# Hybrid layer: gated linear recurrence, windowed attention, merge and gated FFN

A Trainium2 kernel in raw Bass, and a series of changes to it. Each change is traced through the code, then its result is given.

The kernel runs a layer over two halves of 512 tokens: a convolved and gated linear recurrence, chunked attention with a bias and sinks, a gated merge, and then a gated feed-forward stage. Weights arrive in a ring of four slots; GpSimd splits each block into `w_hi` and `w_lo`, and the tensor engine multiplies the split parts into PSUM banks, raising `blocks_done` once per block. The scalar engine evaluates activations and writes the high parts of the split activations. The vector engine does the element-wise work, the scan and the low parts. Each engine has its own instruction stream, and only named semaphore counts order them, with `J = j + KR * h` numbering the recurrent tiles across both halves.

## The inputs

The reference program's inputs, by name, type and shape:

~~~text
x: float32 [1, 1024, 1024]
norm_pre_mix: float32 [1, 1024]
w_in: float32 [1, 1024, 6144]
conv_w: float32 [1, 4, 1280]
conv_b: float32 [1, 1280]
w_rg: float32 [1, 16, 80, 80]
b_rg: float32 [1, 1280]
w_ig: float32 [1, 16, 80, 80]
b_ig: float32 [1, 1280]
lru_lambda: float32 [1, 1280]
attn_sinks: float32 [1, 16]
w_lru_br: float32 [1, 1280, 1024]
w_attn_br: float32 [1, 1024, 1024]
b_gate: float32 [1, 2048]
w_out: float32 [1, 1024, 1024]
norm_post_mix: float32 [1, 1024]
norm_pre_ffn: float32 [1, 1024]
w_ffn_gate: float32 [1, 1024, 2816]
w_ffn_up: float32 [1, 1024, 2816]
w_ffn_down: float32 [1, 2816, 1024]
norm_post_ffn: float32 [1, 1024]
~~~

## The kernel

This version passes the check below. Parts that the changes do not touch are left out, as marked.

~~~python
from contextlib import ExitStack
import numpy as np
import concourse.bass as bass
from concourse import mybir
F32 = mybir.dt.float32
F32R = mybir.dt.float32r
ACT = mybir.ActivationFunctionType
ALU = mybir.AluOpType
AX_X = mybir.AxisListType.X
P = 128
D = 1024
KD = D // P
SEQ = 1024
T = 512
HALVES = SEQ // T
D_RNN = 1280
KR = D_RNN // P
N_BLK = 16
BLK = D_RNN // N_BLK
TAPS = 4
HEADS, KV_HEADS, HD = 16, 4, 64
GRP = HEADS // KV_HEADS
D_KV = KV_HEADS * HD
PAIRS = KV_HEADS // 2
CH = 64
NCH = T // CH
D_FF = 2816
KF = D_FF // P
EPS = 1e-6
LRU_C = 8.0
MASKED = -1e30
RING = 4
CAP = 4 * P
UNIT = [4, 4]
GATE = [3, 3]
L_HEAD = UNIT + UNIT
L_STEP = UNIT + GATE + UNIT
L_TAIL = [3, 3, 2, 2]
V_BLOCKS = [4, 4, 4, 4]
KV = UNIT + UNIT + V_BLOCKS
A_STEP = [2, 2, 2, 2] + [3, 3, 2, 2]
B_STEP = UNIT + UNIT
F_STEP = UNIT + UNIT
DOWN = [4, 4, 4, 4, 3, 3]
MIX_STAGES = [("head", L_HEAD, 2), ("step", L_STEP, KR - 2), ("tail", L_TAIL, 1), ("kv", KV, 1),
              ("q", UNIT, KD), ("a", A_STEP, KD), ("b", B_STEP, KD), ("o", UNIT, KD)]
FFN_STAGES = [("f", F_STEP, KF), ("d", DOWN, KD)]
# ... lines 48 to 53 left out
BASE = []
# ... lines 55 to 61 left out
N_BLOCKS = _n
PARAMS = {}
# ... lines 64 to 69 left out
N_PARAMS = _at
HALVED = PARAMS["b_rg"]
def build(nc, x_d, par_d, alibi_d, eye_d, w_d, x1_d, out_d):
    with ExitStack() as ctx:
# ... lines 74 to 81 left out
        def sem(name):
            return ctx.enter_context(nc.semaphore(name))
# ... lines 84 to 130 left out
        v_lo = at("v_lo", [P, NCH + 1, D_KV], F32R)
        f_hi = at("f_hi", [P, KF, T], F32R, reg_b)
        f_lo = at("f_lo", [P, KF, T], F32R, reg_b + 4 * KF * T)
        assert reg_b + 8 * KF * T <= cursor[0]
        assert sbuf0 + cursor[0] <= nc.sbuf_usable_end, (sbuf0 + cursor[0], nc.sbuf_usable_end)
        ps = ctx.enter_context(nc.psum_tensor("ps", [P, 8, 512], F32))
        BK_STAT = 3
        BK_S, BK_PT, BK_PV = 2, 4, 6
        w_loaded = [sem(f"w_loaded{i}") for i in range(RING)]
        par_loaded, x0_loaded = sem("par_loaded"), sem("x0_loaded")
        alibi_loaded = sem("alibi_loaded")
        xs_loaded = [sem(f"xs_loaded{i}") for i in range(2)]
        x1_stored, out_stored = sem("x1_stored"), sem("out_stored")
        w_hi_made, w_lo_made = sem("w_hi_made"), sem("w_lo_made")
        blocks_done = sem("blocks_done")
        prep_act, prep_dve, zeroed = sem("prep_act"), sem("prep_dve"), sem("zeroed")
        squared, summed, stat_mm, dev_made, rstd_made = (
            sem("squared"), sem("summed"), sem("stat_mm"), sem("dev_made"), sem("rstd_made"))
        normed, h_hi_made, h_lo_made = sem("normed"), sem("h_hi_made"), sem("h_lo_made")
        u_ctx, u_copied, tap0, taps, uc_hi_made, uc_lo_made, pad_zeroed = (
            sem("u_ctx"), sem("u_copied"), sem("tap0"), sem("taps"), sem("uc_hi_made"),
            sem("uc_lo_made"), sem("pad_zeroed"))
        r_made, i_made, th_made, th1_made, root_made, a_made, gelu_made, lru_hi_made = (
            sem("r_made"), sem("i_made"), sem("th_made"), sem("th1_made"), sem("root_made"),
            sem("a_made"), sem("gelu_made"), sem("lru_hi_made"))
        iu_made, recip_made, amp_made, b_made, scanned, h_kept, lru_made, lru_lo_made = (
            sem("iu_made"), sem("recip_made"), sem("amp_made"), sem("b_made"), sem("scanned"),
            sem("h_kept"), sem("lru_made"), sem("lru_lo_made"))
        kept_hi, kept_lo = sem("kept_hi"), sem("kept_lo")
        k_hi_made, k_lo_made, v_hi_made, v_lo_made = (
            sem("k_hi_made"), sem("k_lo_made"), sem("v_hi_made"), sem("v_lo_made"))
        q_hi_made, q_lo_made = sem("q_hi_made"), sem("q_lo_made")
        qk_done, biased, maxed, exped, probed, pt_done, pt_hi_made, pt_lo_made, pv_done = (
            sem("qk_done"), sem("biased"), sem("maxed"), sem("exped"), sem("probed"),
            sem("pt_done"), sem("pt_hi_made"), sem("pt_lo_made"), sem("pv_done"))
        ao_hi_made, ao_lo_made = sem("ao_hi_made"), sem("ao_lo_made")
        ga_made, lru_part = sem("ga_made"), sem("lru_part")
        gb_made, attn_part, merged, mg_hi_made, mg_lo_made = (
            sem("gb_made"), sem("attn_part"), sem("merged"), sem("mg_hi_made"), sem("mg_lo_made"))
        row_out = sem("row_out")
        silu_made, f_made, f_hi_made, f_lo_made = (
            sem("silu_made"), sem("f_made"), sem("f_hi_made"), sem("f_lo_made"))
        scaled, added = sem("scaled"), sem("added")
        waits_closed = sem("waits_closed")
        def wait_pos(eng, s, value):
            if not isinstance(value, int) or value > 0:
                eng.wait_ge(s, value)
        def own_wait(eng):
            eng.sem_inc(waits_closed, 1)
        def col(name, t, n=1):
            return par[:, bass.ds(t + PARAMS[name], n)]
        def half_col(name, t):
            return half_b[:, bass.ds(t + (PARAMS[name] - HALVED), 1)]
        def q_tile(q, pair, j):
            return q[:, bass.ds(pair, 1), :].rearrange("p o (c j t) -> p (o c) j t", j=2, t=CH)[:, :, j, :]
        def rd(ap):
            return ap.bitcast(F32)
        def rstd_of(n):
            return rstd_b if n in (1, 3, 5) else rstd_a
        block = ctx.enter_context(nc.Block())
        @block.sync
        def _(sp_eng):
            def load(dram, g, sizes, n, off0=0):
# ... lines 194 to 216 left out
        @block.gpsimd
        def _(pool):
            nc.gpsimd.memset(ones[:], 1.0).then_inc(zeroed, 1)
            nc.gpsimd.memset(u_carry[:], 0.0).then_inc(zeroed, 1)
            nc.gpsimd.memset(h_carry[:], 0.0).then_inc(zeroed, 1)
            nc.gpsimd.memset(rd(k_hi[:, :, 0:CH]), 0.0).then_inc(zeroed, 1)
            nc.gpsimd.memset(rd(k_lo[:, :, 0:CH]), 0.0).then_inc(zeroed, 1)
            nc.gpsimd.memset(rd(v_hi[0:CH, 0, :]), 0.0).then_inc(zeroed, 1)
            nc.gpsimd.memset(rd(v_lo[0:CH, 0, :]), 0.0).then_inc(zeroed, 1)
            def split(sizes, n, turn):
                for b, size in enumerate(sizes):
                    s, w = b % RING, slice(0, size * P)
                    pool.wait_ge(w_loaded[s], (turn + b // RING + 1) * 16)
                    wait_pos(pool, blocks_done, n + b - RING + 1)
                    own_wait(pool)
                    nc.gpsimd.tensor_scalar(w_hi[:, s, w], w_raw[:, s, w], 1.0, 0.0,
                                            ALU.mult, ALU.add).then_inc(w_hi_made, 1)
                    pool.wait_ge(w_hi_made, n + b + 1)
                    nc.gpsimd.tensor_tensor(w_lo[:, s, w], w_raw[:, s, w], rd(w_hi[:, s, w]),
                                            ALU.subtract).then_inc(w_lo_made, 1)
            def stream(stages, bases):
                for name, sizes, groups in stages:
                    per = 1 if len(sizes) % RING == 0 else 2
                    sizes2, base = sizes * per, bases[name]
                    n_it = groups // per
                    first = 1 if base == 0 else 0
                    assert base % RING == 0 and len(sizes2) % RING == 0
                    turns = len(sizes2) // RING
                    if first:
# ... lines 246 to 248 left out
                    elif n_it > first:
                        with pool.Fori(first, n_it) as g:
                            split(sizes2, g * len(sizes2) + base, g * turns + base // RING)
            for h in range(HALVES):
# ... lines 253 to 256 left out
        def _(pe):
# ... lines 258 to 273 left out
                        mm(ps[:, bank, :], w_hi[:, s, w], x_lo, start=False, stop=False)
                        last = mm(ps[:, bank, :], w_lo[:, s, w], x_hi, start=False,
                                  stop=(k == total - 1))
                        k += 1
                    last.then_inc(blocks_done, 1)
            def stat_sum(n):
                pe.wait_ge(summed, 9 * (n + 1))
                wait_pos(pe, dev_made, n)
                wait_pos(pe, biased, {3: NCH, 2: NCH}.get(n, HALVES * NCH if n > 3 else 0))
                mm(ps[:, BK_STAT, :], ones[:], acc[:], start=True, stop=True).then_inc(stat_mm, 1)
            def gates(h, j, n, sizes, slot, q):
                J = j + KR * h
                last_tile = len(sizes) and sizes[0] == 2
                pe.wait_ge(uc_lo_made, J + (1 if last_tile else 2))
                if last_tile:
                    pe.wait_ge(r_made, J)
                    pe.wait_ge(i_made, J)
                tiles = [(q + d) % 4 for d in (-1, 0, 1)]
                for g in range(2):
                    project(4 + g, n + g, slot + g, sizes[g:g + 1], uc_hi, uc_lo, tiles=tiles)
            def u_unit(h, j, n, slot, ready=None):
                wait_pos(pe, u_copied, (j + KR * h) * 2)
                project(0, n, slot, UNIT, h_hi, h_lo, ready)
            def y_unit(h, j, n, slot):
                wait_pos(pe, gelu_made, j + KR * h)
                project(2, n, slot, UNIT, h_hi, h_lo)
            def recurrent(h):
                base = BASE[h]
                if h:
                    pe.wait_ge(row_out, 2 * (KD * h - 1))
                    pe.wait_ge(biased, NCH * h)
                for j in range(2):
                    n = base["head"] + 4 * j
                    u_unit(h, j, n, 0, (h_lo_made, KD * h) if j == 0 else None)
                    y_unit(h, j, n + 2, 2)
                if h:
                    stat_sum(2)
                else:
                    pass
                pe.wait_ge(pad_zeroed, 2 * (h + 1))
                with pe.Fori(0, 2) as it:
                    for q in range(4):
                        j = it * 4 + (2 + q)
                        n = (it * 4 + q) * 6 + base["step"]
                        slot = 6 * q
                        u_unit(h, j, n, slot)
                        gates(h, j - 2, n + 2, GATE, slot + 2, q)
                        y_unit(h, j, n + 4, slot + 4)
                stat_sum(3 if h else 1)
                gates(h, 8, base["tail"], [3, 3], 0, 0)
                gates(h, 9, base["tail"] + 2, [2, 2], 2, 1)
            def kvq(h):
# ... lines 326 to 332 left out
                project(1, base["kv"] + 2, 2, UNIT, h_hi, h_lo)
                pe.wait_ge(r_made, KR * (h + 1))
                pe.wait_ge(i_made, KR * (h + 1))
                wait_pos(pe, ao_lo_made, 2 * NCH * h)
                for b in range(4):
# ... lines 338 to 357 left out
            def scores(h, c):
                C = NCH * h + c
# ... lines 360 to 373 left out
            def turn_probs(h, c):
                C = NCH * h + c
# ... lines 376 to 381 left out
            def weigh_values(h, c):
                C = NCH * h + c
# ... lines 384 to 394 left out
            def attention(h):
                pe.wait_ge(q_lo_made, KD * (h + 1))
                pe.wait_ge(gelu_made, KR * (h + 1))
                pe.wait_ge(dev_made, 4 if h else 2)
                for c in range(NCH):
                    n = BASE[h]["a"] + 8 * c
                    scores(h, c)
                    wait_pos(pe, ga_made, NCH * h + c) if c else None
                    project(0, n, 0, A_STEP[:4], h_hi, h_lo)
                    if c:
                        weigh_values(h, c - 1)
                    else:
                        pe.wait_ge(v_hi_made, 3 * (h + 1))
                        pe.wait_ge(v_lo_made, 3 * (h + 1))
                        pe.wait_ge(lru_lo_made, KR * (h + 1))
                    wait_pos(pe, lru_part, NCH * h + c) if c else None
                    project(1, n + 4, 0, A_STEP[4:], lru_hi, lru_lo)
                    turn_probs(h, c)
                weigh_values(h, NCH - 1)
            def attn_branch(h):
                base = BASE[h]["b"]
                def pair(c, wait0, wait1):
                    pe.wait_ge(*wait0)
                    project(0, c * 4 + base, 0, UNIT, h_hi, h_lo)
                    pe.wait_ge(*wait1)
                    if isinstance(c, int):
                        pe.wait_ge(ao_lo_made, 2 * NCH * (h + 1))
                    project(1, c * 4 + (base + 2), 2, UNIT, q_hi, q_lo)
                pair(0, (ga_made, NCH * (h + 1)), (lru_part, NCH * (h + 1)))
                with pe.Fori(1, KD) as c:
                    pair(c, (gb_made, c + KD * h), (attn_part, c + KD * h))
# ... lines 426 to 435 left out
            def ffn_up(h):
                base = BASE[h]["f"]
                def tile(t, n, ready=None):
                    project(0, n, 0, UNIT, h_hi, h_lo, ready)
                    return n
                for t in range(2):
                    if t == 0:
                        pe.wait_ge(row_out, 2 * (16 + KD * h - 1))
                    else:
                        pe.wait_ge(silu_made, KF * h + t)
                    project(0, base + 4 * t, 0, UNIT, h_hi, h_lo,
                            (h_lo_made, KD * (2 + h)) if t == 0 else None)
                    if t == 0:
                        pe.wait_ge(row_out, 2 * (16 + KD * h))
                    else:
                        pe.wait_ge(f_made, KF * h + t)
                    project(1, base + 4 * t + 2, 2, UNIT, h_hi, h_lo)
                stat_sum(6 if h else 4)
                with pe.Fori(2, KF) as t:
                    pe.wait_ge(silu_made, t + KF * h)
                    project(0, t * 4 + base, 0, UNIT, h_hi, h_lo)
                    pe.wait_ge(f_made, t + KF * h)
                    project(1, t * 4 + (base + 2), 2, UNIT, h_hi, h_lo)
            pe.wait_ge(zeroed, 7)
            stat_sum(0)
            for h in range(HALVES):
# ... lines 462 to 466 left out
                out_tiles(KD * h, BASE[h]["o"], UNIT, mg_hi, mg_lo,
                          [(gb_made, KD * (h + 1)), (attn_part, KD * (h + 1))],
                          (mg_lo_made, KD * h))
            for h in range(HALVES):
                ffn_up(h)
                if h == 0:
                    stat_sum(5)
                out_tiles(16 + KD * h, BASE[h]["d"], DOWN, f_hi, f_lo,
                          [(silu_made, KF * (h + 1)), (f_made, KF * (h + 1))],
                          (f_lo_made, KF * h))
            stat_sum(7)
        @block.scalar
        def _(act):
            fn = nc.scalar.activation
            def load_xs(s, t, src):
                act.dma_start(xs[:, t % 2, :], src[t]).then_inc(xs_loaded[t % 2], 16)
            def deviation(n):
                act.wait_ge(stat_mm, n + 1)
                fn(rstd_of(n)[:], ps[:, BK_STAT, :], ACT.Sqrt, bias=eps_ap, scale=1.0 / D)\
                    .then_inc(dev_made, 1)
            def square(n, t, src):
                wait_pos(act, summed, n * 9 + t + 1)
                fn(sq[:], src, ACT.Square).then_inc(squared, 1)
            def norm_hi(k, t):
                act.wait_ge(normed, KD * k + t + 1)
                fn(h_hi[:, t, :], tmp[:, t % 2, :], ACT.Copy).then_inc(h_hi_made, 1)
            def conv_in(h, j, n, q):
                J = j + KR * h
                act.wait_ge(blocks_done, n + 2)
                wait_pos(act, taps, J * 3)
                own_wait(act)
                fn(u_raw[:, 0:TAPS - 1], u_carry[:, bass.ds(j, 1), :], ACT.Copy).then_inc(u_ctx, 1)
                fn(u_raw[:, TAPS - 1:], ps[:, 0, :], ACT.Copy).then_inc(u_copied, 1)
                act.wait_ge(u_ctx, J + 1)
                own_wait(act)
                fn(u_carry[:, bass.ds(j, 1), :], ps[:, 0, T - TAPS + 1:T], ACT.Copy)\
                    .then_inc(u_copied, 1)
                act.wait_ge(u_copied, J * 2 + 1)
                own_wait(act)
                fn(uc[:, q, :], u_raw[:, 0:T], ACT.Identity, bias=col("conv_b", j),
                   scale=col("conv_w", j)).then_inc(tap0, 1)
            def conv_hi(h, j, q):
                act.wait_ge(taps, (j + KR * h) * 3 + 3)
                fn(uc_hi[:, q, :], uc[:, q, :], ACT.Copy).then_inc(uc_hi_made, 1)
            def gate_fns(h, j, n):
                J = j + KR * h
                act.wait_ge(blocks_done, n + 2)
                own_wait(act)
                fn(g_r[:], ps[:, 4, :], ACT.Tanh, bias=half_col("b_rg", j), scale=0.5)\
                    .then_inc(r_made, 1)
                fn(g_i[:], ps[:, 5, :], ACT.Tanh, bias=half_col("b_ig", j), scale=0.5)\
                    .then_inc(i_made, 1)
                act.wait_ge(r_made, J + 1)
                own_wait(act)
                fn(g_r[:], g_r[:], ACT.Tanh, bias=sp2[:, bass.ds(j, 1)],
                   scale=sp2[:, bass.ds(j, 1)]).then_inc(th_made, 1)
                act.wait_ge(th_made, J + 1)
                fn(g_a[:], g_r[:], ACT.Identity, bias=one_ap).then_inc(th1_made, 1)
            def gate_root(h, j):
                J = j + KR * h
                act.wait_ge(th1_made, J + 1)
                fn(g_r[:], g_r[:], ACT.Sqrt).then_inc(root_made, 1)
            def gelu(h, j, n, q):
                J = j + KR * h
                act.wait_ge(blocks_done, n + 2)
                fn(gy[:, q, :], ps[:, 2, :], ACT.Gelu_apprx_tanh).then_inc(gelu_made, 1)
            def decay(h, j):
                act.wait_ge(amp_made, j + KR * h + 1)
                fn(g_a[:], g_a[:], ACT.Identity, bias=neg_ap, scale=2.0).then_inc(a_made, 1)
            def lru_out_hi(h, j):
                act.wait_ge(lru_made, j + KR * h + 1)
                own_wait(act)
                fn(lru_hi[:, bass.ds(j, 1), :], g_h[:], ACT.Copy).then_inc(lru_hi_made, 1)
            def recurrent(h):
                base = BASE[h]
                if h:
                    act.wait_ge(added, 0) if False else None
                for j in range(2):
                    n = base["head"] + 4 * j
                    conv_in(h, j, n, j)
                    conv_hi(h, j, j)
                    gelu(h, j, n + 2, j)
                if h:
                    residual(0)
                else:
                    for t in range(2):
# ... lines 553 to 576 left out
            def kvq(h):
                n = BASE[h]["kv"]
                if h:
                    act.wait_ge(blocks_done, n)
                    fn(k_hi[:, :, 0:CH], rd(k_hi[:, :, T:T + CH]), ACT.Copy).then_inc(kept_hi, 1)
                    fn(v_hi[0:CH, 0, :], rd(v_hi[0:CH, NCH, :]), ACT.Copy).then_inc(kept_hi, 1)
                    act.wait_ge(kept_hi, 2)
                else:
                    act.wait_ge(zeroed, 7)
                for p in range(PAIRS):
                    act.wait_ge(blocks_done, n + 2 * (p + 1))
                    fn(k_hi[:, p, CH:CH + T], ps[:, p, :], ACT.Copy).then_inc(k_hi_made, 1)
                act.wait_ge(blocks_done, n + 8)
                fn(v_hi[:, 1:NCH + 1:2, :], ps[:, 4:8, 0:D_KV], ACT.Copy).then_inc(v_hi_made, 1)
                act.wait_ge(v_hi_made, 3 * h + 1)
                fn(v_hi[CH:P, 0:NCH:2, :], rd(v_hi[0:CH, 1:NCH + 1:2, :]), ACT.Copy)\
                    .then_inc(v_hi_made, 1)
                fn(v_hi[0:CH, 2:NCH + 1:2, :], rd(v_hi[CH:P, 1:NCH + 1:2, :]), ACT.Copy)\
                    .then_inc(v_hi_made, 1)
                act.wait_ge(lru_lo_made, KR * (h + 1))
                with act.Fori(0, 4) as it:
                    for q in range(2):
                        t = it * 2 + q
                        act.wait_ge(blocks_done, t * 2 + (BASE[h]["q"] + 2))
                        own_wait(act)
                        fn(q_tile(q_hi, it, q), ps[:, q, :].rearrange("p (c t) -> p c t", t=CH),
                           ACT.Copy).then_inc(q_hi_made, 1)
            def attention(h):
                def exps(C):
                    act.wait_ge(maxed, C * 4 + 4)
                    for i in range(8):
                        fn(prob[:, i, :], prob[:, i, :], ACT.Exp, bias=stat[:, 2, i:i + 1],
                           accum_out=stat[:, 3, i:i + 1]).then_inc(exped, 1)
                    fn(stat[:, 4, :], stat[:, 1, :], ACT.Exp).then_inc(exped, 1)
                def gate(c, C):
                    act.wait_ge(blocks_done, c * 8 + (BASE[h]["a"] + 4))
                    wait_pos(act, lru_part, C)
                    own_wait(act)
                    fn(tmp[:, 0, :], ps[:, 0, :], ACT.Tanh, bias=half_col("b_gate_lru", c),
                       scale=0.5).then_inc(ga_made, 1)
                def out_hi(c, C):
                    act.wait_ge(pv_done, C + 1)
                    own_wait(act)
                    for half in range(2):
                        r = slice(64 * half, 64 * half + 64)
                        fn(q_hi[r, :, bass.ds(c * P, P)],
                           ps[r, BK_PV + half, :].rearrange("p (t q) -> p t q", q=P),
                           ACT.Copy).then_inc(ao_hi_made, 1)
                def turned_hi(C):
                    act.wait_ge(pt_done, C + 1)
                    fn(pt_hi[:, :, :], ps[:, BK_PT:BK_PT + 2, :].rearrange("p b (i k) -> p (b i) k", i=4),
                       ACT.Copy).then_inc(pt_hi_made, 1)
                def chunk(c, C):
                    exps(C)
                    gate(c, C)
                    if not isinstance(c, int):
                        out_hi(c - 1, C - 1)
                    turned_hi(C)
                chunk(0, NCH * h)
                if h == 0:
                    act.wait_ge(biased, 1)
                    act.dma_start(alibi[:], alibi_d[1]).then_inc(alibi_loaded, 16)
                with act.Fori(1, NCH) as c:
                    chunk(c, c + NCH * h)
                out_hi(NCH - 1, NCH * (h + 1) - 1)
            def attn_branch(h):
                def tile(c, C):
                    act.wait_ge(blocks_done, c * 4 + (BASE[h]["b"] + 2))
                    wait_pos(act, attn_part, C) if not isinstance(c, int) else \
                        act.wait_ge(lru_part, NCH * (h + 1))
                    own_wait(act)
                    fn(tmp[:, 0, :], ps[:, 0, :], ACT.Tanh, bias=half_col("b_gate_attn", c),
                       scale=0.5).then_inc(gb_made, 1)
                    act.wait_ge(merged, C + 1)
                    own_wait(act)
                    fn(mg_hi[:, bass.ds(c, 1), :], tmp[:, 1, :], ACT.Copy, scale=0.5)\
                        .then_inc(mg_hi_made, 1)
                tile(0, KD * h)
                with act.Fori(1, KD) as c:
                    tile(c, c + KD * h)
            def row_tile(n, r0, t, q, done_after):
                act.wait_ge(blocks_done, done_after)
                own_wait(act)
                fn(rows[:, bass.ds(t, 1), :], ps[:, q, :], ACT.Copy).then_inc(row_out, 1)
                act.wait_ge(summed, t + (9 * n + 1))
                fn(sq[:], ps[:, q, :], ACT.Square).then_inc(row_out, 1)
            def rows_out(n, r0, base, size, between):
                for t in range(2):
                    row_tile(n, r0, t, t, base + size * (t + 1))
                between()
                with act.Fori(1, KD // 2) as it:
                    for q in range(2):
                        t = it * 2 + q
                        row_tile(n, r0, t, q, t * size + (base + size))
            def normed_stream(k, s, src):
                for t in range(2):
                    load_xs(s, t, src)
# ... lines 674 to 701 left out
            act.dma_start(alibi[:], alibi_d[0]).then_inc(alibi_loaded, 16)
            act.wait_ge(zeroed, 7)
            one_ap, neg_ap, eps_ap = 1.0, -1.0, EPS
            act.wait_ge(x0_loaded, 16 * KD)
# ... lines 706 to 722 left out
                if h == 0:
                    rows_out(n, 0, o, 2, lambda: normed_stream(1, 1, x_d[1]))
                else:
                    act.wait_ge(x1_stored, 16 * KD)
                    rows_out(n, KD, o, 2, lambda: normed_stream(2, 3, x1_d[0]))
            for h in range(HALVES):
                def tile(t, F):
                    act.wait_ge(blocks_done, t * 4 + (BASE[h]["f"] + 2))
                    if isinstance(t, int) and t == 0:
                        act.wait_ge(h_lo_made, KD * (3 + h))
                    else:
                        act.wait_ge(f_made, F)
                    fn(tmp[:, 0, :], ps[:, 0, :], ACT.Silu).then_inc(silu_made, 1)
                    act.wait_ge(f_made, F + 1)
                    own_wait(act)
                    fn(f_hi[:, bass.ds(t, 1), :], tmp[:, 1, :], ACT.Copy).then_inc(f_hi_made, 1)
                for t in range(2):
                    tile(t, KF * h + t)
                if h == 0:
                    residual(1)
                else:
                    final(0)
                with act.Fori(2, KF) as t:
                    tile(t, t + KF * h)
                if h == 0:
                    deviation(5)
                    act.wait_ge(x1_stored, 2 * 16 * KD)
                    act.wait_ge(f_lo_made, KF)
                    act.wait_ge(blocks_done, BASE[0]["d"])
                    normed_stream(3, 5, x1_d[1])
# ... lines 753 to 758 left out
        def _(dve):
            tt, ts, stt = nc.vector.tensor_tensor, nc.vector.tensor_scalar, nc.vector.scalar_tensor_tensor
            def open_sum(n):
                wait_pos(dve, stat_mm, n)
                wait_pos(dve, summed, 9 * n)
                nc.vector.memset(acc[:], 0.0).then_inc(summed, 1)
# ... lines 765 to 768 left out
            def invert(n):
                dve.wait_ge(dev_made, n + 1)
                nc.vector.reciprocal(rstd_of(n)[:], rstd_of(n)[:]).then_inc(rstd_made, 1)
            def normalise(k, gain, rstd, src, loaded):
                for t in range(KD):
                    dve.wait_ge(*loaded(t))
                    if t >= 2:
                        dve.wait_ge(h_lo_made, KD * k + t - 1)
                    stt(tmp[:, t % 2, :], src(t), col(gain, t), rstd[:], ALU.mult, ALU.mult)\
                        .then_inc(normed, 1)
                    if t >= 1:
                        norm_lo(k, t - 1)
                norm_lo(k, KD - 1)
# ... lines 782 to 786 left out
            def xs_at(s):
                return lambda t: (xs_loaded[t % 2], 16 * (4 * s + t // 2 + 1))
            def conv(h, j, q):
                J = j + KR * h
# ... lines 791 to 796 left out
            def conv_lo(h, j, q):
                J = j + KR * h
# ... lines 799 to 801 left out
            def recurrence(h, j, q):
                J = j + KR * h
                dve.wait_ge(i_made, J + 1)
                stt(g_i[:], g_i[:], 1.0, uc[:, q, :], ALU.add, ALU.mult).then_inc(iu_made, 1)
                dve.wait_ge(th1_made, J + 1)
                nc.vector.reciprocal(g_a[:], g_a[:]).then_inc(recip_made, 1)
                dve.wait_ge(root_made, J + 1)
                dve.wait_ge(recip_made, J + 1)
                tt(g_r[:], g_r[:], g_a[:], ALU.mult).then_inc(amp_made, 1)
                dve.wait_ge(amp_made, J + 1)
                dve.wait_ge(iu_made, J + 1)
                tt(g_i[:], g_i[:], g_r[:], ALU.mult).then_inc(b_made, 1)
                dve.wait_ge(b_made, J + 1)
                dve.wait_ge(a_made, J + 1)
                nc.vector.tensor_tensor_scan(g_h[:], g_a[:], g_i[:], h_carry[:, bass.ds(j, 1)],
                                             ALU.mult, ALU.add).then_inc(scanned, 1)
                dve.wait_ge(scanned, J + 1)
                own_wait(dve)
                nc.vector.tensor_copy(h_carry[:, bass.ds(j, 1)], g_h[:, T - 1:T]).then_inc(h_kept, 1)
                dve.wait_ge(gelu_made, J + 1)
                dve.wait_ge(h_kept, J + 1)
                tt(g_h[:], g_h[:], gy[:, q, :], ALU.mult).then_inc(lru_made, 1)
                dve.wait_ge(lru_hi_made, J + 1)
                dve.wait_ge(lru_made, J + 1)
                tt(lru_lo[:, bass.ds(j, 1), :], g_h[:], rd(lru_hi[:, bass.ds(j, 1), :]), ALU.subtract)\
                    .then_inc(lru_lo_made, 1)
            def recurrent(h):
                dve.wait_ge(tap0, KR * h + 1)
                nc.vector.memset(rd(uc_hi[:, 3, :]), 0.0).then_inc(pad_zeroed, 1)
                nc.vector.memset(rd(uc_lo[:, 3, :]), 0.0).then_inc(pad_zeroed, 1)
                for j in range(2):
                    conv(h, j, j)
                    conv_lo(h, j, j)
                if h:
                    residual(0)
                else:
                    open_sum(1)
                    for t in range(KD):
                        add_square(1, t, (squared, KD + t + 1))
                dve.wait_ge(pad_zeroed, 2 * (h + 1))
                with dve.Fori(0, 2) as it:
                    for q in range(4):
                        j = it * 4 + (2 + q)
                        conv(h, j, (2 + q) % 4)
                        conv_lo(h, j, (2 + q) % 4)
                        recurrence(h, j - 2, q)
                invert(3 if h else 1)
                for j in (8, 9):
                    recurrence(h, j, j % 4)
            def kvq(h):
# ... lines 852 to 857 left out
                else:
                    dve.wait_ge(zeroed, 7)
                for p in range(PAIRS):
                    dve.wait_ge(k_hi_made, PAIRS * h + p + 1)
# ... lines 862 to 877 left out
            def attention(h):
                sink = par[:, PARAMS["sink"]:PARAMS["sink"] + 8]
                S = ps[:, BK_S:BK_S + 2, :].rearrange("p b (i k) -> p (b i) k", i=4)
                PT = ps[:, BK_PT:BK_PT + 2, :].rearrange("p b (i k) -> p (b i) k", i=4)
                def softmax_in(C):
                    dve.wait_ge(qk_done, C + 1)
                    wait_pos(dve, pt_done, C)
                    stt(prob[:], S, HD ** -0.5, alibi[:], ALU.mult, ALU.add).then_inc(biased, 1)
                    dve.wait_ge(biased, C + 1)
                    nc.vector.tensor_reduce(stat[:, 0, :], prob[:], AX_X, ALU.max).then_inc(maxed, 1)
                    dve.wait_ge(maxed, C * 4 + 1)
                    tt(stat[:, 0, :], stat[:, 0, :], sink, ALU.max).then_inc(maxed, 1)
                    dve.wait_ge(maxed, C * 4 + 2)
                    tt(stat[:, 1, :], sink, stat[:, 0, :], ALU.subtract).then_inc(maxed, 1)
                    ts(stat[:, 2, :], stat[:, 0, :], -1.0, None, ALU.mult).then_inc(maxed, 1)
                def softmax_out(C):
                    dve.wait_ge(exped, C * 9 + 9)
                    tt(stat[:, 3, :], stat[:, 3, :], stat[:, 4, :], ALU.add).then_inc(probed, 1)
                    dve.wait_ge(probed, C * 3 + 1)
                    nc.vector.reciprocal(stat[:, 5, :], stat[:, 3, :]).then_inc(probed, 1)
                    dve.wait_ge(probed, C * 3 + 2)
                    tt(prob[:], prob[:], stat[:, 5, :].rearrange("p (i o) -> p i o", o=1)
                       .broadcast_to([P, 8, 2 * CH]), ALU.mult).then_inc(probed, 1)
                def out_lo(c, C):
                    for half in range(2):
                        r = slice(64 * half, 64 * half + 64)
                        dve.wait_ge(ao_hi_made, C * 2 + (half + 1))
                        q = (r, slice(None), bass.ds(c * P, P))
                        tt(q_lo[q], ps[r, BK_PV + half, :].rearrange("p (t q) -> p t q", q=P),
                           rd(q_hi[q]), ALU.subtract).then_inc(ao_lo_made, 1)
                def chunk(c, C):
                    softmax_in(C)
                    softmax_out(C)
                    if not isinstance(c, int):
                        out_lo(c - 1, C - 1)
                    dve.wait_ge(ga_made, C + 1)
                    dve.wait_ge(blocks_done, c * 8 + (BASE[h]["a"] + 8))
                    stt(rows[:, bass.ds(c, 1), :], tmp[:, 0, :], 1.0, ps[:, 1, :], ALU.add, ALU.mult)\
                        .then_inc(lru_part, 1)
                    dve.wait_ge(pt_hi_made, C + 1)
                    tt(pt_lo[:], PT, rd(pt_hi[:]), ALU.subtract).then_inc(pt_lo_made, 1)
                dve.wait_ge(alibi_loaded, 16)
                if h:
                    dve.wait_ge(x1_stored, 16 * KD)
                chunk(0, NCH * h)
                dve.wait_ge(alibi_loaded, 32)
                with dve.Fori(1, NCH) as c:
                    chunk(c, c + NCH * h)
                out_lo(NCH - 1, NCH * (h + 1) - 1)
            def attn_branch(h):
                def tile(c, C):
                    dve.wait_ge(gb_made, C + 1)
                    dve.wait_ge(blocks_done, c * 4 + (BASE[h]["b"] + 4))
                    stt(tmp[:, 1, :], tmp[:, 0, :], 1.0, ps[:, 1, :], ALU.add, ALU.mult)\
                        .then_inc(attn_part, 1)
                    dve.wait_ge(attn_part, C + 1)
                    tt(tmp[:, 1, :], tmp[:, 1, :], rows[:, bass.ds(c, 1), :], ALU.add).then_inc(merged, 1)
                    dve.wait_ge(mg_hi_made, C + 1)
                    stt(mg_lo[:, bass.ds(c, 1), :], tmp[:, 1, :], 0.5, rd(mg_hi[:, bass.ds(c, 1), :]),
                        ALU.mult, ALU.subtract).then_inc(mg_lo_made, 1)
                tile(0, KD * h)
                with dve.Fori(1, KD) as c:
                    dve.wait_ge(mg_lo_made, c + KD * h)
                    tile(c, c + KD * h)
            def rows_in(n, r0, between):
                open_sum(n)
                for t in range(2):
                    add_square(n, t, (row_out, 2 * (r0 + t + 1)))
                between()
                with dve.Fori(2, KD) as t:
                    add_square(n, t, (row_out, t * 2 + 2 * (r0 + 1)))
# ... lines 949 to 965 left out
            def sq_base(n):
                return KD * {0: 0, 1: 1, 3: 2, 5: 3}[n]
# ... lines 968 to 972 left out
            def step(ins):
                done[0] += 1
                ins.then_inc(prep_dve, 1)
                dve.wait_ge(prep_dve, done[0])
# ... lines 977 to 983 left out
            step(tt(s, e, s2, ALU.mult))
            step(tt(s2, s, s, ALU.mult))
            step(ts(poly, s2, 1.0 / 17, None, ALU.mult))
            for m in (15, 13, 11, 9, 7, 5, 3):
                step(stt(poly, poly, 1.0 / m, s2, ALU.add, ALU.mult))
            step(stt(poly, poly, 1.0, s, ALU.add, ALU.mult))
            step(ts(s2, par[:, PARAMS["lam"]:PARAMS["lam"] + KR], -2.0, 0.0, ALU.mult, ALU.max))
            step(stt(sp2[:], poly, 4.0, s2, ALU.mult, ALU.add))
            normalise(0, "g_pre_mix", rstd_a, lambda t: rows[:, t, :], lambda t: (x0_loaded, 16 * KD))
            for h in range(HALVES):
                recurrent(h)
                kvq(h)
                attention(h)
                attn_branch(h)
                dve.wait_ge(mg_lo_made, KD * (h + 1))
                if h == 0:
                    rows_in(2, 0, lambda: normalise(1, "g_pre_mix", rstd_b,
                                                    lambda t: xs[:, t % 2, :], xs_at(1)))
                else:
                    rows_in(4, KD, lambda: normalise(2, "g_pre_ffn", rstd_b,
                                                     lambda t: xs[:, t % 2, :], xs_at(3)))
            for h in range(HALVES):
                def tile(t, F):
                    dve.wait_ge(silu_made, F + 1)
                    dve.wait_ge(blocks_done, t * 4 + (BASE[h]["f"] + 4))
                    if not isinstance(F, int) or F:
                        dve.wait_ge(f_lo_made, F)
                    tt(tmp[:, 1, :], ps[:, 1, :], tmp[:, 0, :], ALU.mult).then_inc(f_made, 1)
                    dve.wait_ge(f_hi_made, F + 1)
                    dve.wait_ge(f_made, F + 1)
                    tt(f_lo[:, bass.ds(t, 1), :], tmp[:, 1, :], rd(f_hi[:, bass.ds(t, 1), :]),
                       ALU.subtract).then_inc(f_lo_made, 1)
                for t in range(2):
                    tile(t, KF * h + t)
                if h == 0:
                    residual(1)
                else:
                    invert(6)
                    add_norm(6, "g_post_ffn", 2 * KD, 6, None)
                with dve.Fori(2, KF) as t:
                    tile(t, t + KF * h)
                if h == 0:
                    dve.wait_ge(f_lo_made, KF)
                    invert(5)
                    dve.wait_ge(rstd_made, 6)
                    normalise(3, "g_pre_ffn", rstd_b, lambda t: xs[:, t % 2, :], xs_at(5))
                rows_in(6 + h, 16 + KD * h, lambda: None)
            invert(7)
            add_norm(7, "g_post_ffn", 3 * KD, 7, None)
def k_tiles(w):
    return w.reshape(-1, P, w.shape[1]).transpose(1, 0, 2)
def cols(w, c):
    return k_tiles(w[:, c * P:(c + 1) * P]).reshape(P, -1)
def weight_streams(w_in, w_rg, w_ig, w_lru_br, w_attn_br, w_out, w_gate, w_up, w_down):
    bounds = np.cumsum([0, D_RNN, D_RNN, HEADS * HD, D_KV, D_KV, D, D])
    u, y, q, k, v, gl, ga = [w_in[:, bounds[i]:bounds[i + 1]] for i in range(7)]
    order = [(2 * p + half) * GRP + a for p in range(PAIRS) for a in range(GRP) for half in range(2)]
    q = q.reshape(D, HEADS, HD)[:, order].reshape(D, -1)
    w_attn_br = w_attn_br.reshape(HEADS, HD, D)[order].reshape(-1, D)
    def gate(w, j, last=False):
        full = np.zeros((D_RNN + 2 * P, D_RNN), w.dtype)
        for b in range(N_BLK):
            full[P + b * BLK:P + (b + 1) * BLK, b * BLK:(b + 1) * BLK] = w[b]
        part = full[j * P:(j + (2 if last else 3)) * P, j * P:(j + 1) * P]
        return k_tiles(part).reshape(P, -1)
    def cat(*parts):
        return np.concatenate(parts, axis=1)
    return {
# ... lines 1052 to 1060 left out
        "o": np.stack([cat(cols(w_out, t), cols(w_out, t + 1)) for t in range(0, KD, 2)]),
        "f": np.stack([cat(cols(w_gate, t), cols(w_up, t)) for t in range(KF)]),
        "d": np.stack([cat(cols(w_down, t), cols(w_down, t + 1)) for t in range(0, KD, 2)]),
    }
def by_tile(v):
    return v.reshape(-1, P).T
# ... lines 1067 to 1079 left out
def kernel(**inputs):
# ... lines 1081 to 1102 left out
    dram = {k: nc.dram_tensor(k, v.shape, F32, kind="ExternalInput").ap() for k, v in arrays.items()}
    x1 = nc.dram_tensor("x1_scratch", (HALVES, KD, P, T), F32).ap()
    out = nc.dram_tensor("out_t", (HALVES, KD, P, T), F32, kind="ExternalOutput").ap()
# ... lines 1106 to 1111 left out
~~~

## The check

Each version is built for the chip and then run in the instruction-level simulator with its race detector on. The run must end, and the outputs must be finite and agree with the reference within bounds. A version can fail by a data race (a PSUM bank conflict among them), a semaphore race, a deadlock, NaN or inf, wrong values, a read of memory that it has not written, or a refusal by the build. The simulator fills memory that was never written with NaN and refuses most reads of bytes that still belong to an earlier tile.

## Change 1, to the kernel above

~~~diff
--- before.py
+++ after.py
@@ -228,7 +228,6 @@
                     s, w = b % RING, slice(0, size * P)
                     pool.wait_ge(w_loaded[s], (turn + b // RING + 1) * 16)
                     wait_pos(pool, blocks_done, n + b - RING + 1)
-                    own_wait(pool)
                     nc.gpsimd.tensor_scalar(w_hi[:, s, w], w_raw[:, s, w], 1.0, 0.0,
                                             ALU.mult, ALU.add).then_inc(w_hi_made, 1)
                     pool.wait_ge(w_hi_made, n + b + 1)
@@ -285,9 +284,8 @@
                 J = j + KR * h
                 last_tile = len(sizes) and sizes[0] == 2
                 pe.wait_ge(uc_lo_made, J + (1 if last_tile else 2))
-                if last_tile:
-                    pe.wait_ge(r_made, J)
-                    pe.wait_ge(i_made, J)
+                wait_pos(pe, r_made, J)
+                wait_pos(pe, i_made, J)
                 tiles = [(q + d) % 4 for d in (-1, 0, 1)]
                 for g in range(2):
                     project(4 + g, n + g, slot + g, sizes[g:g + 1], uc_hi, uc_lo, tiles=tiles)
~~~

The change drops `own_wait(pool)` from `split` and makes `gates` wait on `r_made` and `i_made` for every tile instead of only the last. Two things are to be checked: whether the waits on `w_loaded[s]` and `blocks_done` both hold the `tensor_scalar` that writes `w_hi`, and whether `r_made` and `i_made` can reach `J` without work that stands behind the waiting `gates`.

The body of `own_wait` is `eng.sem_inc(waits_closed, 1)`, an increment that holds nothing back by itself. Without it, the lines on `w_loaded[s]` and `blocks_done` still stand in one stream directly ahead of `nc.gpsimd.tensor_scalar`, so both counts must be reached before it starts. The first is the full 16 of the slot's load. The second, `n + b - RING + 1` with `RING` 4, covers block n+b-4, the previous user of slot `b % RING`. The Trainium skill's TensorE page says that matmuls complete in program order, so this count frees the slot of `w_hi`.

In `gates`, `project(4 + g, ...)` writes banks 4 and 5. `r_made` and `i_made` reach `J` through the two Tanh passes of tile J-1 that read `ps[:, 4, :]` and `ps[:, 5, :]`. Those passes wait for the two gate blocks of tile J-1, which stand earlier in the tensor queue. The kernel above passes, so these reads already precede tile J's matmuls and cannot depend on them. The new waits name those same reads, and at `J` 0 the threshold is 0. No circle forms.

Verdict: it passes the check.

Result: the version passed the check.

## Change 2, on top of change 1

~~~diff
--- before.py
+++ after.py
@@ -228,6 +228,7 @@
                     s, w = b % RING, slice(0, size * P)
                     pool.wait_ge(w_loaded[s], (turn + b // RING + 1) * 16)
                     wait_pos(pool, blocks_done, n + b - RING + 1)
+                    own_wait(pool)
                     nc.gpsimd.tensor_scalar(w_hi[:, s, w], w_raw[:, s, w], 1.0, 0.0,
                                             ALU.mult, ALU.add).then_inc(w_hi_made, 1)
                     pool.wait_ge(w_hi_made, n + b + 1)
@@ -509,6 +510,7 @@
             def gate_fns(h, j, n):
                 J = j + KR * h
                 act.wait_ge(blocks_done, n + 2)
+                wait_pos(act, scanned, J)
                 own_wait(act)
                 fn(g_r[:], ps[:, 4, :], ACT.Tanh, bias=half_col("b_rg", j), scale=0.5)\
                     .then_inc(r_made, 1)
@@ -522,7 +524,6 @@
                 fn(g_a[:], g_r[:], ACT.Identity, bias=one_ap).then_inc(th1_made, 1)
             def gate_root(h, j):
                 J = j + KR * h
-                act.wait_ge(th1_made, J + 1)
                 fn(g_r[:], g_r[:], ACT.Sqrt).then_inc(root_made, 1)
             def gelu(h, j, n, q):
                 J = j + KR * h
@@ -811,13 +812,13 @@
                 tt(g_i[:], g_i[:], g_r[:], ALU.mult).then_inc(b_made, 1)
                 dve.wait_ge(b_made, J + 1)
                 dve.wait_ge(a_made, J + 1)
+                wait_pos(dve, lru_lo_made, J)
                 nc.vector.tensor_tensor_scan(g_h[:], g_a[:], g_i[:], h_carry[:, bass.ds(j, 1)],
                                              ALU.mult, ALU.add).then_inc(scanned, 1)
                 dve.wait_ge(scanned, J + 1)
                 own_wait(dve)
                 nc.vector.tensor_copy(h_carry[:, bass.ds(j, 1)], g_h[:, T - 1:T]).then_inc(h_kept, 1)
                 dve.wait_ge(gelu_made, J + 1)
-                dve.wait_ge(h_kept, J + 1)
                 tt(g_h[:], g_h[:], gy[:, q, :], ALU.mult).then_inc(lru_made, 1)
                 dve.wait_ge(lru_hi_made, J + 1)
                 dve.wait_ge(lru_made, J + 1)
@@ -993,7 +994,6 @@
                 kvq(h)
                 attention(h)
                 attn_branch(h)
-                dve.wait_ge(mg_lo_made, KD * (h + 1))
                 if h == 0:
                     rows_in(2, 0, lambda: normalise(1, "g_pre_mix", rstd_b,
                                                     lambda t: xs[:, t % 2, :], xs_at(1)))
@@ -1021,7 +1021,6 @@
                 with dve.Fori(2, KF) as t:
                     tile(t, t + KF * h)
                 if h == 0:
-                    dve.wait_ge(f_lo_made, KF)
                     invert(5)
                     dve.wait_ge(rstd_made, 6)
                     normalise(3, "g_pre_ffn", rstd_b, lambda t: xs[:, t % 2, :], xs_at(5))
~~~

The change restores `own_wait(pool)`, adds waits on `scanned` and `lru_lo_made`, and removes waits on `th1_made`, `h_kept`, `mg_lo_made` and `f_lo_made`. Two things are to be checked: whether the copy into `h_carry` has read `g_h` before the multiply by `gy` overwrites it, and whether the last reads of `tmp[:, 1, :]` in `attn_branch` and the FFN loop finish before `normalise` rewrites it.

The scan fills the 512 columns of `g_h`. The `tensor_copy` into `h_carry` then reads `g_h[:, T - 1:T]`, column 511, and raises `h_kept`. Next `tt(g_h[:], g_h[:], gy[:, q, :], ALU.mult)` writes all 512 columns. Between copy and multiply stands only `dve.wait_ge(gelu_made, J + 1)`; for tile 0 the scalar engine raises that count in its head loop, before the tile's gates. The last vector count waited for is `scanned`, raised ahead of the copy, and the new `lru_lo_made` wait stands ahead of the scan. No semaphore covers the copy's read.

By the Trainium skill's VectorE page an fp32 `tensor_tensor` writes one element a cycle, and by its PSUM page the queue is strict FIFO, so a chip would write column 511 long after the copy's one read. The detector still sees an unordered read and write.

The second place holds. `normalise` waits for `xs` loads. The scalar engine issues them after `blocks_done` of `o` blocks that multiply `mg_lo`, and in the FFN after `act.wait_ge(f_lo_made, KF)`. The version breaks at the multiply, from `J` 0.

Verdict: it fails with a data race.

Result: the version failed with a data race.

~~~text
RaceCondition: Single-core race (core 0)
WRITE(g_h_87) without proper synchronization with prior op READ(g_h_87) which is DVE instruction #71, but this WRITE is only synchronized with DVE instructions through #70.
Prior Instruction I-9617 : DVE TensorCopy out=[dt.float32@h_carry_60_set:R[DVE_tmp_9613][[10, 128], [1, 1]]] in=[dt.float32@g_h_87_set+511:[[512, 128], [1, 1]]]  update:S[h_kept]++1
Current Instruction I-9619 : DVE TensorTensor wait:S[gelu_made]>=R[DVE_tmp_9595] out=[dt.float32@g_h_87_set:[[512, 128], [1, 512]]] in=[dt.float32@g_h_87_set:[[512, 128], [1, 512]], dt.float32@gy_80_set:[[2048, 128], [1, 512]]] op=AluOpType.mult  update:S[lru_made]++1
~~~

## Change 3, on top of change 1

~~~diff
--- before.py
+++ after.py
@@ -228,6 +228,7 @@
                     s, w = b % RING, slice(0, size * P)
                     pool.wait_ge(w_loaded[s], (turn + b // RING + 1) * 16)
                     wait_pos(pool, blocks_done, n + b - RING + 1)
+                    own_wait(pool)
                     nc.gpsimd.tensor_scalar(w_hi[:, s, w], w_raw[:, s, w], 1.0, 0.0,
                                             ALU.mult, ALU.add).then_inc(w_hi_made, 1)
                     pool.wait_ge(w_hi_made, n + b + 1)
@@ -509,6 +510,7 @@
             def gate_fns(h, j, n):
                 J = j + KR * h
                 act.wait_ge(blocks_done, n + 2)
+                wait_pos(act, scanned, J)
                 own_wait(act)
                 fn(g_r[:], ps[:, 4, :], ACT.Tanh, bias=half_col("b_rg", j), scale=0.5)\
                     .then_inc(r_made, 1)
@@ -993,7 +995,6 @@
                 kvq(h)
                 attention(h)
                 attn_branch(h)
-                dve.wait_ge(mg_lo_made, KD * (h + 1))
                 if h == 0:
                     rows_in(2, 0, lambda: normalise(1, "g_pre_mix", rstd_b,
                                                     lambda t: xs[:, t % 2, :], xs_at(1)))
@@ -1021,7 +1022,6 @@
                 with dve.Fori(2, KF) as t:
                     tile(t, t + KF * h)
                 if h == 0:
-                    dve.wait_ge(f_lo_made, KF)
                     invert(5)
                     dve.wait_ge(rstd_made, 6)
                     normalise(3, "g_pre_ffn", rstd_b, lambda t: xs[:, t % 2, :], xs_at(5))
~~~

The change restores `own_wait(pool)`, adds a `scanned` wait in `gate_fns`, and removes the vector engine's waits on `mg_lo_made` after `attn_branch` and on `f_lo_made` before `invert(5)`. Two things are to be checked: whether the last reads of `tmp[:, 1, :]` for `mg_lo` and `f_lo` finish before `normalise` rewrites it, and whether `scanned` can reach `J` without work queued behind `gate_fns`.

The stt that makes the last `mg_lo` tile reads `tmp[:, 1, :]`. For the first half, `normalise` rewrites that row at t = 1, after `xs_loaded[1]` reaches 16 * (4 + 0 + 1) = 80. The load that completes this count is issued in `normed_stream(1, 1, x_d[1])`, which `rows_out` calls after two `row_tile` waits, on `blocks_done` at o+2 and o+4. Those blocks multiply all eight `mg_lo` tiles, and their call carries `(mg_lo_made, KD * h)`. The second half has the same chain through `normed_stream(2, 3, x1_d[0])`.

In the FFN, `normalise` waits for 16 * 21 = 336. The scalar engine issues that load behind `act.wait_ge(f_lo_made, KF)`, which is all 22 reads for `f_lo`. Both rewrites stay ordered.

For `gate_fns` of tile J, `scanned` needs the scan of tile J-1, whose last foreign count is `a_made` from `decay`. `decay` rewrites the single `g_a` in place, so it stands ahead of `gate_fns`, and its `amp_made` wait puts the vector engine past every earlier wait. Nothing queued behind `gate_fns` is needed.

Verdict: it passes the check.

Result: the version passed the check.
